# A change to a kernel

A Trainium2 kernel in Tile. Each change is traced through the code before it is run; then its result is given, and at the end why.

## The inputs

From the reference program:

~~~python
D_MODEL = 1024
BATCH = 1
SEQ = 1024
DEPTH = 1
DEC_BATCH = 8
DEC_SEQ = 8
PAST_LEN = 4096
PAGE_SIZE = 128
N_HEADS = 8
N_KV_HEADS = 2
HEAD_DIM = 64
GQA_GROUP = N_HEADS // N_KV_HEADS
IDX_HEADS = 8
IDX_DIM = 64
TOPK_MAX = 256
Q_BLOCK = 128
GLA_HEADS = 4
GLA_DK_TOT = D_MODEL // 2
GLA_DV_TOT = D_MODEL
GLA_DK = GLA_DK_TOT // GLA_HEADS
GLA_DV = GLA_DV_TOT // GLA_HEADS
GATE_RANK = 16
GATE_TAU = 16.0
GLA_CHUNK = 64
D_FF = 4 * D_MODEL
NORM_EPS = 1e-5
DN_ALPHA = (2 * DEPTH) ** 0.25
DN_BETA = (8 * DEPTH) ** -0.25
PROJ_SPLITS = (
    ('q_a', N_HEADS * HEAD_DIM),
    ('k_a', N_KV_HEADS * HEAD_DIM),
    ('v_a', N_KV_HEADS * HEAD_DIM),
    ('q_i', IDX_HEADS * IDX_DIM),
    ('k_i', IDX_DIM),
    ('w_i', IDX_HEADS),
    ('q_b', GLA_DK_TOT),
    ('k_b', GLA_DK_TOT),
    ('v_b', GLA_DV_TOT),
    ('g_b', GLA_DV_TOT),
    ('a_b', GATE_RANK),
    ('gate_a', D_MODEL),
    ('gate_b', D_MODEL),
)
kernel_name = 'dsa_gla_gated_hybrid_step'
def setup_inputs(seed: int = 0) -> dict:
    key = jax.random.key(seed)
    ks = jax.random.split(key, 24)
    f32 = jnp.float32
    n_pages = PAST_LEN // PAGE_SIZE
    used = DEC_BATCH * n_pages
    n_pool = used + max(1, used // 4)
    def nrm(k, shape, scale):
        return jax.random.normal(k, shape, f32) * scale
    page_table = jax.random.permutation(ks[0], n_pool)[:used].reshape(DEC_BATCH, n_pages).astype(jnp.int32)
    return {
        'x_prompt': nrm(ks[1], (BATCH, SEQ, D_MODEL), 1.0),
        'x_sample': nrm(ks[2], (DEC_BATCH, DEC_SEQ, D_MODEL), 1.0),
        'cache_k': nrm(ks[3], (DEPTH, n_pool, PAGE_SIZE, N_KV_HEADS, HEAD_DIM), 1.0),
        'cache_v': nrm(ks[4], (DEPTH, n_pool, PAGE_SIZE, N_KV_HEADS, HEAD_DIM), 1.0),
        'cache_kidx': nrm(ks[5], (DEPTH, n_pool, PAGE_SIZE, IDX_DIM), 1.0),
        'state_gla': nrm(ks[6], (DEPTH, DEC_BATCH, GLA_HEADS, GLA_DK, GLA_DV), 0.5),
        'page_table': page_table,
        'w_in': nrm(ks[7], (DEPTH, D_MODEL, D_IN), D_MODEL ** -0.5),
        'w_alpha2': nrm(ks[8], (DEPTH, GATE_RANK, GLA_DK_TOT), GATE_RANK ** -0.5),
        'b_alpha': nrm(ks[9], (DEPTH, GLA_DK_TOT), 0.1),
        'gla_norm_g': 1.0 + nrm(ks[10], (DEPTH, GLA_DV), 0.02),
        'w_attn_o': nrm(ks[11], (DEPTH, N_HEADS * HEAD_DIM, D_MODEL), (N_HEADS * HEAD_DIM) ** -0.5),
        'w_gla_o': nrm(ks[12], (DEPTH, GLA_DV_TOT, D_MODEL), GLA_DV_TOT ** -0.5),
        'w_out': nrm(ks[13], (DEPTH, D_MODEL, D_MODEL), DN_BETA * D_MODEL ** -0.5),
        'ln1_g': 1.0 + nrm(ks[14], (DEPTH, D_MODEL), 0.02),
        'ln1_b': nrm(ks[15], (DEPTH, D_MODEL), 0.02),
        'w_ff1': nrm(ks[16], (DEPTH, D_MODEL, D_FF), D_MODEL ** -0.5),
        'w_ff2': nrm(ks[17], (DEPTH, D_FF, D_MODEL), DN_BETA * D_FF ** -0.5),
        'ln2_g': 1.0 + nrm(ks[18], (DEPTH, D_MODEL), 0.02),
        'ln2_b': nrm(ks[19], (DEPTH, D_MODEL), 0.02),
    }
def setup_inputs(seed=0):
    import zlib
    import numpy as np
    out = dict(_drawn_inputs(seed))
    spreads = {}
    factors = {'gla_norm_g': 25.03,
     'ln1_g': 2.757,
     'ln1_b': 2.762,
     'ln2_g': 8.436,
     'ln2_b': 8.232,
     'cache_k': 3.815,
     'cache_v': 2.992,
     'cache_kidx': 3.147}
    for name, (base, spread) in spreads.items():
        noise = np.random.default_rng([zlib.crc32(name.encode()), seed]).standard_normal(out[name].shape)
        drawn = base * np.exp(spread * noise) if base else spread * noise
        out[name] = __import__('jax').numpy.asarray(drawn.astype(out[name].dtype))
    for name, factor in factors.items():
        out[name] = (out[name] * factor).astype(out[name].dtype)
    return out
~~~

## The kernel

This version passes the check below. Parts that the changes do not touch are left out, as marked.

~~~python
from collections import deque
from contextlib import ExitStack
import numpy as np
import concourse.bacc as bacc
import concourse.bass as bass
import concourse.tile as tile
from concourse import bass_utils, mybir
from concourse._compat import with_exitstack
from concourse.masks import make_identity
F32 = mybir.dt.float32
F32R = mybir.dt.float32r
BF = mybir.dt.bfloat16
# ... lines 13 to 41 left out
NRW = 6
# ... lines 43 to 92 left out
class Clock:
# ... lines 94 to 101 left out
        self.after = {}
# ... lines 103 to 107 left out
    def take(self, tile, name, tag, bufs):
        k = (name, self.seen.get((name, None), 0))
# ... lines 110 to 113 left out
        if self.uses:
            free = self.free.setdefault(tag, [0.0] * bufs)
            self.left[n] = (self.uses.get(k, 0), tag)
# ... lines 117 to 119 left out
            else:
                t = self.t["pe"] + 3.0
                self.owed[tag] = self.owed.get(tag, 0) + 1
# ... lines 123 to 125 left out
    def drop(self, n):
        k = self.key.get(n)
# ... lines 128 to 130 left out
        if n in self.left:
# ... lines 132 to 134 left out
            else:
                del self.left[n]
                if self.owed.get(tag, 0):
# ... lines 138 to 148 left out
    def ready(self, ap):
        name, lo, hi = self.span(ap)
        return max((t for a, b, t in self.written.get(name, ()) if a < hi and b > lo), default=0.0)
    def bank(self, tile):
# ... lines 153 to 155 left out
        i = min(free, key=lambda i: self.used.get(self.banks[i], 0.0))
        self.after[name] = self.used.get(self.banks[i], 0.0)
        self.banks[i] = name
    def cost(self, e, op, outs, ins):
# ... lines 160 to 167 left out
        if e == "dve":
            return 0.069 + n * {"reciprocal": 0.00625, "tensor_tensor_scan": 0.0021}.get(op, 0.00104) + 0.06 * (aps > 3)
# ... lines 170 to 187 left out
    def note(self, e, op, a, k):
        ap = [x for x in a if isinstance(x, bass.AP)]
        outs = [k[n] for n in ("out", "accum_out") if isinstance(k.get(n), bass.AP)]
        ins = [x for n, x in k.items() if n not in ("out", "accum_out") and isinstance(x, bass.AP)]
        if isinstance(k.get("out"), bass.AP):
# ... lines 193 to 199 left out
        start = max([self.t[e]] + [self.ready(x) for x in ins] + [self.after.get(x.tensor.name, 0.0) for x in outs])
        held = e in self.shared and self.locks(e, op, outs, ins)
# ... lines 202 to 205 left out
        if e == "act" and "dma" not in op:
            f = {AF.Ln: 1, AF.Sqrt: 2, AF.Exp: 0, AF.Tanh: 0}.get(a[2] if len(a) > 2 else k.get("func"), self.table)
# ... lines 208 to 213 left out
        if "dma" in op:
            x = outs[0]
            n = x.size() if callable(x.size) else x.size
            self.ring[e] = max(self.ring.get(e, 0.0), end + 0.6) + 4 * n / 360e3
# ... lines 218 to 220 left out
        lag = LAGS.get(e, LAG) + (POOLLAG * (end - start) if e == "pool" and "dma" not in op else 0.0)
        for x in ins + outs:
            name = x.tensor.name
            self.used[name] = max(self.used.get(name, 0.0), end + lag)
        for x in outs:
            name, lo, hi = self.span(x)
            w = [r for r in self.written.get(name, ()) if not (lo <= r[0] and r[1] <= hi)]
# ... lines 228 to 271 left out
        while not all(s.done for s in list(until)):
# ... lines 273 to 333 left out
def front(ph, tc, env, A, O):
# ... lines 335 to 394 left out
    live = []
    def task(gen):
        live[:] = [x for x in live if not x.done]
        live.append(order.add(gen, engines=(), at=len(live)))
        return gen
    def room(tag, n):
        if tag == "pg":
            return lambda: not clock.uses or sum(len(clock.free[t]) for t, _ in PGS) >= n
        return lambda: not clock.uses or len(clock.free.get(tag, range(99))) >= n
# ... lines 404 to 449 left out
    def w_get(i):
        w_ahead(min(i + (i not in env["alone"]), len(jobs) - 1))
        hs, ls = [], []
        for x in owed.pop(i, ()):
            force(x)
        for h, l, kn in wt.pop(i):
# ... lines 456 to 499 left out
    def gather():
        i, g = pieces.pop(0)
# ... lines 502 to 704 left out
    def idx_prompt():
# ... lines 706 to 714 left out
        for h in range(8):
            yield lambda: h in qis
            q = qis.pop(h)
# ... lines 718 to 747 left out
    def idx_sample():
# ... lines 749 to 802 left out
        for qq in range(4):
            rs = [], []
            for p in range(4):
# ... lines 806 to 811 left out
                kh, kl = raw.pop(n)
# ... lines 813 to 864 left out
    def va_job(w):
# ... lines 866 to 871 left out
        order.add(va_tail(vf.pop(0)), at=0)
# ... lines 873 to 892 left out
        def __init__(self, name, tiles, sign=0, cst_=None):
# ... lines 894 to 1246 left out
        at, kt = yield from quads(0)
# ... lines 1248 to 1341 left out
    units = [(qt, 2 * g + hp) for g in range(2) for qt in range(7, -1, -1) for hp in range(2)]
# ... lines 1343 to 1345 left out
    def loadq(i):
        if i < len(units):
            qt, hp = units[i]
# ... lines 1349 to 1365 left out
    def at_soft():
# ... lines 1367 to 1381 left out
        for i, (qt, hp) in enumerate(units):
            yield lambda: len(soft) < 2
            loadq(i + 2)
            q = qs.pop(i)
            g = hp // 2
            if i == len(units) // 2 - 2:
# ... lines 1388 to 1415 left out
            if i == len(units) - 1:
# ... lines 1417 to 1421 left out
    def at_pv():
# ... lines 1423 to 1450 left out
        for _ in units:
# ... lines 1452 to 1487 left out
            kv["pv"] = kv.get("pv", 0) + 1
# ... lines 1489 to 1507 left out
    def more_gates(n):
        for _ in range(n):
            if gates:
                f, i = gates.pop(0)
# ... lines 1512 to 1533 left out
        some = room("pg", OBROOM)
# ... lines 1535 to 1565 left out
    held = []
# ... lines 1567 to 1578 left out
    def gated_job(f):
        def run(w):
# ... lines 1581 to 1583 left out
            gt = gts.pop(f)
# ... lines 1585 to 1599 left out
    at = {}
# ... lines 1601 to 1618 left out
    def mix(i, w):
# ... lines 1620 to 1628 left out
        yield from mm3(ps, w[0], w[1], [x[0] for x in r], [x[1] for x in r])
        unpin(ps)
        g, t = gp.pop(i)
# ... lines 1632 to 1662 left out
        on = zt["on"]
        yield [rsum[0]]
        pm = bank("plm")[:, :384]
        pe.matmul(pm, on, rsum[0], start=True, stop=True)
# ... lines 1667 to 1719 left out
    def other(f):
        if f % 2 == 0:
            x_load(f + 2, 1)
        yield from project(f, 1, kept.pop(f))
# ... lines 1724 to 1788 left out
    order.add(at_load(), at=0)
# ... lines 1790 to 1798 left out
def back(ph, tc, env, A, O):
# ... lines 1800 to 1806 left out
    pgs = ph.enter_context(tc.tile_pool(name="bpg", bufs=1, reuse_waits="tile"))
# ... lines 1808 to 1822 left out
    for name, shape, dt, bufs in (("pg", [P, 2, 384], F32, NBP), ("cw", [P, 2, 512], F32, NCW), ("sm", [P, 384], F32, NBS), ("on", [P, P], F32, 1), ("ab", [P, 8], F32, 1),
                                  ("tall", [P, 4, TS], F32, 1), ("rcs", [P, 4], F32, 1), ("r3", [P, 8], F32, 2), ("msk", [P, 1024], BF, 3),
                                  ("aq", [P, 8, 16], F32R, 1), ("aqz", [P, 256], F32R, 2), ("amx", [P, 9], F32, 2),
                                  ("asm", [P, 8], F32, 2), ("asn", [P, TS], BF, 2), ("bw", [P, 2, 512], F32, NBW), ("rw", [P, 4, P], F32, NRW)):
        pgs.tile(shape, dt, name=f"first_{name}", tag=name, bufs=bufs)
    on = own("on", [P, P])
    pool.memset(on, 1.0 / 1024)
    eps = env["eps"]
    class Weights:
# ... lines 1832 to 1837 left out
        def load(self):
# ... lines 1839 to 1841 left out
            if self is W and 3 <= i < 6:
# ... lines 1843 to 1845 left out
            for k in range(0, 0 if rs else kt, 4):
                if self is V and clock.free.get("own msk", [0]):
                    r = clock.take(pgs.tile([P, 4, P], F32, name=f"{self.name}r{i}_{k}", tag="msk", bufs=3), f"{self.name}r{i}_{k}", "own msk", 3)
                else:
                    r = clock.take(pgs.tile([P, 4, P], F32, name=f"{self.name}r{i}_{k}", tag="rw", bufs=NRW), f"{self.name}r{i}_{k}", "brw", NRW)
# ... lines 1851 to 1868 left out
        def get(self, i, splits=1, raws=4):
            self.ahead(i, splits, raws)
            ts = self.t.pop(i)
            return [t[:, 0, k, :] for t in ts for k in range(4)], [t[:, 1, k, :] for t in ts for k in range(4)]
# ... lines 1873 to 1879 left out
    W = Weights("w", place)
# ... lines 1881 to 2037 left out
    def outputs(c, get, make, early=()):
# ... lines 2039 to 2046 left out
        for f in range(8):
# ... lines 2048 to 2051 left out
            w = get(f)
# ... lines 2053 to 2072 left out
    def project():
        for _ in range(4):
            W.load()
        outs = env["outs"]
        for i in range(4):
            W.ahead(i, 0, NRW)
            if i % 2 and len(outs) > 1:
                outs.pop(0)()
        for i, _ in enumerate(ln_rest(0, [x[:, i] for x in env["resid"][0] for i in range(2)], env["ln0"], 0, emit_h(0), 1)):
            if i == 8:
                outs.pop(0)()
# ... lines 2084 to 2113 left out
    def k_split(n):
        r = kraw.pop(n)
# ... lines 2116 to 2151 left out
    def at_scores():
# ... lines 2153 to 2157 left out
        for p in range(4):
            yield lambda: p in qzs
            qz = qzs.pop(p)
# ... lines 2161 to 2224 left out
    def at_values():
        for p in range(4):
# ... lines 2227 to 2243 left out
            for blk in range(8):
                n = p * 8 + blk
                r = vraw.pop(n)
# ... lines 2247 to 2291 left out
    def merge():
# ... lines 2293 to 2301 left out
        at = []
# ... lines 2303 to 2307 left out
        def split(f):
            g = gt.pop(f)[:, 0, :n2]
# ... lines 2310 to 2313 left out
        for f in range(8):
            yield V.landed(1 if f else 2)
            w = V.get(f, 1, 3)
# ... lines 2317 to 2327 left out
        yield from outputs(2, lambda f: V.get(8 + f, 1, 4), wide)
    def ff1_first(ws, c, a, more=None):
        n = CH[c][1]
        ps = [bank("pf1", True) for _ in ws]
        for ks in [[k] for k in range(KFIRST)] + [list(range(KFIRST, 8))]:
            if more and ks[-1] == 7:
                more()
            for f, w in enumerate(ws):
# ... lines 2336 to 2359 left out
        act.activation(t[:, 0, :n], r[:, :n], AF.Copy)
        sub(t[:, 1, :n], r[:, :n], f32(t[:, 0, :n]))
        a[f, c] = (t[:, 0, :n], t[:, 1, :n])
    def ff2_pair(ws, c, a, np_):
        n = CH[c][1]
        r = [a[k, c] for k in range(np_)]
        ps = [bank("pf2", True) for _ in ws]
        for ks in [[k] for k in range(np_)] if c else (range(np_ - 1), range(np_ - 1, np_)):
            for p, w in zip(ps, ws):
                if c:
                    yield [r[ks[0]][1]]
                yield from mm3(p[:, :n], w, r, ks)
        for f, p in enumerate(ps):
            unpin(p)
            ff2_out(p, f, c, True)
        yield ()
    def ff2_unit(w, f, c, a, np_, first):
        n = CH[c][1]
        ps = bank("pf2", True)
        yield from mm3(ps[:, :n], w, [a[k, c] for k in range(np_)])
        unpin(ps)
        return ff2_out(ps, f, c, first)
    def ff2_out(ps, f, c, first):
        n = CH[c][1]
        if first and f % 2 == 0 and c == 2:
            acc[f // 2, c] = page(f"acc{f}{c}", F32)
        o = acc[f // 2, c][:, f % 2, :n]
        if first and c == 2:
            h, l = hc[f, c]
            dve.scalar_tensor_tensor(o, f32(h), ALPHA, ps[:, :n], op0=OP.mult, op1=OP.add)
            dve.scalar_tensor_tensor(o, f32(l), ALPHA, o, op0=OP.mult, op1=OP.add)
        else:
            dve.tensor_tensor(o, o, ps[:, :n], op=OP.add)
        return o
    def emit_y(c):
        c0, n = CH[c]
        def emit(f, z, b):
            act.activation(z, z, AF.Identity, bias=b)
            sp.dma_start(O["yT"][f][:, c0:c0 + n], z)
            yield ()
        return emit
    plan = [((0, 1), k, 4) for k in range(0, 32, 4)] + [((2,), k, 8) for k in range(0, 32, 8)]
    first = []
    for cc, k0, np_ in plan:
        first.append(len(W.src))
        if cc == (2,) and k0 == 0:
            last_at = first[-1]
        for f in range(np_):
            W.add(A["wff1"][k0 + f], 8)
        for f in range(8):
            W.add(A["wff2"][f][:, k0:k0 + np_, :], np_)
    def feed():
        for i0, (cc, k0, np_) in zip(first, plan):
            a, z, s = {}, {c: [] for c in cc}, {}
            if k0 == 0:
                ws = {}
                for c in cc:
                    for f in range(np_ + 8):
                        if c == cc[0]:
                            ws[f] = W.get(i0 + f, 2 if c == 2 else 3 - f if f < 4 else min(2, np_ + 7 - f), NRW)
                        if c == 1 and f in (np_ + 3, np_ + 6):
                            W.ahead(i0 + np_ + 7, (f - np_) // 3, NRW)
                        w = ws[f] if c < cc[-1] else ws.pop(f)
                        if f < np_ == 4 and (c or f < NFIRST):
                            w4 = [w] if f == 0 else w4 + [w]
                            if f == (3 if c else NFIRST - 1):
                                yield from ff1_first(w4, c, a, None)
                        elif f < np_:
                            if f == 0:
                                yield lambda: (1, c) in normed
                            if k0 == 0 and c == 0:
                                W.ahead(i0 + f + 2, 0, NRW)
                            yield from ff1_unit(w, f, c, a)
                        elif f < np_ + 1 + (c < 2):
                            w3 = [w] if f == np_ else w3 + [w]
                        elif f == np_ + 1 + (c < 2):
                            yield from ff2_pair(w3 + [w], c, a, np_)
                        else:
                            yield from ff2_unit(w, f - np_, c, a, np_, True)
                flags.add("start")
# ... lines 2440 to 2446 stand in the diff
            if len(cc) > 1:
                units[1:3] = units[2:0:-1]
            ws = {}
            for f, c in units:
                    if f not in ws:
                        ws[f] = W.get(i0 + np_ + f, *((2, NRW) if cc == (2,) else ()))
                    w = ws[f] if c < cc[-1] else ws.pop(f)
                    n = CH[c][1]
                    final = c == 2 and k0 + np_ == 32
                    if final and f == 0:
                        norms.append(order.add(ln_last(c, z[c], 2, emit_y(c)), at=sum(not x.done for x in norms)))
                    if final and f == 6:
                        yield lambda: "shifted" in flags
                    z[c].append((yield from ff2_unit(w, f, c, a, np_, False)))
                    if k0 + np_ == 32 and not final:
                        if f == 0:
                            s[c] = small("ls")
                        if f < 7 or c < 2:
                            add(s[c][:, :n], z[c], f)
                        if f == 7:
                            norm(c, z[c], s[c][:, :n], 2, emit_y(c), 2)
    def main():
        yield from project()
        yield from feed()
    order.add(at_values(), margin=M_VA, slack=8.0)
    order.add(at_queries(), margin=M_SC)
    order.add(at_scores(), margin=M_SC, slack=8.0)
    order.add(merge(), margin=M_SD)
    order.add(main(), engines=())
    order.run(order.streams)
IN_COLS = {"q_a": 0, "k_a": 512, "v_a": 640, "q_i": 768, "k_i": 1280, "w_i": 1344, "q_b": 1352, "k_b": 1864,
           "v_b": 2376, "g_b": 3400, "a_b": 4424, "gate_a": 4440, "gate_b": 5464}
def arrange(inp):
    f = {k: np.asarray(v) for k, v in inp.items()}
    cont = np.ascontiguousarray
    x = np.concatenate([f["x_prompt"].reshape(TP, 1024), f["x_sample"].reshape(TS, 1024)], 0)
    w_in = f["w_in"][0]
    def fm(w, nk):
        return cont(w.reshape(nk, P, -1, P).transpose(2, 1, 0, 3))
    c = IN_COLS
    misc = np.zeros((1024, P), np.float32)
    misc[:, 0:64] = w_in[:, c["k_i"]:c["k_i"] + 64]
    misc[:, 64:80] = w_in[:, c["a_b"]:c["a_b"] + 16]
    misc[:, 96:104] = w_in[:, c["w_i"]:c["w_i"] + 8]
    cols = [w_in[:, c["q_i"]:c["q_i"] + 512], misc, w_in[:, c["k_a"]:c["k_a"] + 256], w_in[:, :512]]
    for h in range(4):
        cols += [w_in[:, c["q_b"] + 128 * h:c["q_b"] + 128 * (h + 1)], w_in[:, c["k_b"] + 128 * h:c["k_b"] + 128 * (h + 1)]]
    cols += [w_in[:, c["g_b"]:c["g_b"] + 1024], w_in[:, c["gate_a"]:]]
    a = {
        "xT": cont(x.T.reshape(KT, P, T)),
        "w1": fm(np.concatenate(cols, 1), 8),
        "wvb": cont(w_in[:, c["v_b"]:c["v_b"] + 1024].reshape(8, P, 4, 256).transpose(2, 1, 0, 3)),
        "wa2": cont(f["w_alpha2"][0]),
        "b_alpha": cont(f["b_alpha"][0].reshape(4, P).T),
        "gla_norm_g": cont(f["gla_norm_g"][0].reshape(2, P).T),
        "ln": cont(np.stack([f[n][0].reshape(8, P).T for n in ("ln1_g", "ln1_b", "ln2_g", "ln2_b")], 1)),
        "wao": fm(f["w_attn_o"][0], 4),
        "wgo": fm(f["w_gla_o"][0], 8),
        "wout": fm(f["w_out"][0], 8),
        "wff1": fm(f["w_ff1"][0], 8),
        "wff2": fm(f["w_ff2"][0], 32),
        "ciT": cont(f["cache_kidx"][0].reshape(NPOOL, 32, 4, 64).transpose(0, 3, 2, 1).reshape(NPOOL * 8, 1024)),
        "kT": cont(f["cache_k"][0].reshape(NPOOL, 32, 4, P).transpose(0, 3, 2, 1).reshape(NPOOL * P, P)),
        "vv": cont(f["cache_v"][0].reshape(NPOOL * 32, 512)),
        "state": cont(f["state_gla"][0][[0, 2, 4, 6, 1, 3, 5, 7]]),
        "page_table": cont(f["page_table"]),
        "page_rows": cont(f["page_table"].reshape(2, 2, 2, 32).transpose(1, 3, 2, 0).reshape(P, 2)),
    }
    return a
OUT = {"yT": (8, P, T), "kaT": (P, T), "vaT": (P, T), "kidxT": (64, T), "gla_p": (4, P, 256), "gla_s": (8, 4, P, 256)}
def build(arrays, uses):
    nc = bacc.Bacc("TRN2", target_bir_lowering=False, num_devices=1, dynamic_dma_scratch_size=SCRATCH)
    A = {k: nc.dram_tensor(k, v.shape, mybir.dt.from_np(v.dtype), kind="ExternalInput").ap() for k, v in arrays.items()}
    O = {k: nc.dram_tensor(k, s, F32, kind="ExternalOutput").ap() for k, s in OUT.items()}
    try:
        with tile.TileContext(nc) as tc:
            return nc, hybrid_step(tc, A, O, uses)
    except Counted as c:
        return None, c.args[0]
def kernel(**inputs):
    arrays = arrange(inputs)
    uses = build(arrays, {})[1]
    nc = build(arrays, uses)[0]
    r = bass_utils.run_bass_kernel_spmd(nc, [arrays], core_ids=[0]).results[0]
    return outputs(r)
def outputs(r):
    y = np.asarray(r["yT"]).reshape(1024, T).T
    k = np.asarray(r["kaT"]).T
    v = np.asarray(r["vaT"]).T
    i = np.asarray(r["kidxT"]).T
# ... lines 2537 to 2542 left out
~~~

## The check

Each version is built for the chip and then run in the instruction-level simulator with its race detector on. The run must end, and the outputs must be finite and agree with the reference within bounds. A version can fail by a data race, a semaphore race, a deadlock, NaN or inf, wrong values, a read of memory that it has not written, or a refusal by the build. The simulator fills memory that was never written with NaN and refuses most reads of bytes that still belong to an earlier tile. Tile gives a tile its slot at its first write; tiles of one tag take their slots in the order in which the code first writes them, while other ready work may be reordered; a deadlock over slots is found when the kernel is built.

## Change 1, to the kernel above

~~~diff
--- before.py
+++ after.py
@@ -2440,7 +2440,7 @@
                 continue
             else:
                 for f in range(np_):
-                    w = W.get(i0 + f, *((2, NRW) if cc == (2,) else ()))
+                    w = W.get(i0 + f, *((2, NRW) if cc == (2,) or f == np_ - 1 else ()))
                     for c in cc:
                         yield from ff1_unit(w, f, c, a)
             units = [(f, c) for f in range(8) for c in cc]
~~~

### Trace

1. There is one hunk, in `feed()`, in the `else` branch for plan entries with `k0 != 0`. The call `W.get(i0 + f, ...)` now gets `(2, NRW)` also when `f == np_ - 1`. For `cc == (0, 1)`, `np_ = 4`, so f = 3 changes from the defaults `splits=1, raws=4` to `2, 6`. For `cc == (2,)` nothing changes. The places touched are tag "rw" (`NRW = 6` slots of `[P, 4, P]`), tag "bw" (`NBW` slots of `[P, 2, 512]`), and the issue times of loads and splits. No shape, PSUM bank or operand changes.

2. Affected trips. `plan` has (0,1) entries at k0 = 0, 4, ..., 28. The entry k0 = 0 takes the other branch and ends in `continue`. So k0 = 4, ..., 28 are affected, seven calls. Each entry adds 4 + 8 = 12 W jobs, so with first index b the changed calls are `get(b + 12m + 3, 2, 6)` for m = 1 to 7.

3. Does the lookahead reach past the list? At m = 7 the call looks at b+87 and onwards. The entry's eight wff2 jobs are b+88 to b+95, and the (2,) entries follow with 16 jobs each. Two jobs ahead is b+89, and six raw tiles further are one-tile wff2 jobs, so at most about b+95. All exist, since `plan` is filled with `W.add` before `feed()` runs.

4. Does `get` return the right weight? `self.ahead(i, splits, raws)` runs first and then `self.t.pop(i)`. The pop is by the index i, so splitting i+1 and i+2 early does not alter which tiles are popped. The following `W.get(i0 + np_ + f)` at f = 0 and 1 pops jobs already split. The k0 = 0 branch does the same: `W.get(i0 + f, 2 if c == 2 else 3 - f ...)` runs deep and later calls ask for less. Values stay the same.

5. Split slots, taking one "bw" tile per four k (`t[:, 0, k, :]`, k in 0..3). A wff1 job with 8 k has two tiles and a wff2 job with `np_ = 4` one.
 - f = 0, 1, 2 (unchanged): the job and its successor, 2 + 2 = 4 tiles.
 - f = 3 before: 2 + 1 = 3. After: 2 + 1 + 1 = 4.
 - f = 0 of the second loop: jobs 0 and 1, already present.
 The peak of this stream is the same 4. At k0 = 0, `3 - f` at f = 0 asks for four wff1 jobs, 8 tiles, of which four are "bw" tiles, and `ws` keeps them for c = 1. The extra tile fits under demands W already makes.

6. Could the extra bw tile wait on matmuls not yet written? At the f = 3 call, `yield from ff1_unit(w, 2, c, a)` has finished for c = 0 and 1, so the readers of job 2's two tiles stand earlier in the code. `units[1:3] = units[2:0:-1]` makes the order (0,0), (1,0), (0,1), (1,1): jobs 0 and 1 are live together, which needed both split before as well. Within W this closes.

7. Raw slots, W alone. Up to six raw tiles are outstanding against six slots. `project()` calls `W.ahead(i, 0, NRW)` and the (2,) entries call `(2, NRW)`, so six is a depth the loader takes. A raw tile's reader is the split, made in index order. W alone closes.

8. Raw slots shared with V. `load` puts a V raw tile in "msk" (3 slots) if `clock.free.get("own msk", [0])` is truthy, else in "rw". `merge()` calls `V.get(f, 1, 3)` and later `V.get(8 + f, 1, 4)`. With W at 4 and V at 4, three of them in msk, rw would need 5 of 6. With W at 6 it can need 7. Does that close a cycle? A V load would wait for the oldest W raw tile to be released by its split. That split may be written later in the code, but it can still be scheduled unless it is itself behind work that the waiting V load holds up, such as the V split for its tile or a V matmul.

9. That cycle tested. `merge()` has `yield V.landed(1 if f else 2)` before its `V.get`, so V's split is not written until the clock counts the raw tile as landed, and other streams can write work meanwhile. For a tag with no free slot, `take` records `t = self.t["pe"] + 3.0` and `self.owed[tag]`, so overdraft is a handled case of the clock, not proof of hardware order. In the printed part of step 8's second phase, `outputs(2, ...)` calls `get(f)` with its waits in unseen lines. The body of `ahead`, and whether V shares "bw", are also left out. No cycle is shown; the margin does shrink from one spare slot to an overdraft of one if both streams peak together. Step 8's sum takes `raws` as tiles, which the left-out body does not confirm.

10. Do early DMAs read or overwrite anything wrong? The sources are `A["wff1"]` and `A["wff2"]`, ExternalInput tensors written by no instruction. The destinations are Tile-managed tiles, whose slot reuse waits for release, and the semaphores are Tile's. Moving a load earlier adds no unordered access and no unwritten read. The splits fill the same bw tiles before the matmuls read them.

11. Space: no `bufs` value or pool is changed, so SBUF and PSUM totals stay. Engines and dtypes of the splits are those used for every other job.

12. Weighing. Values, races, bounds and space close. The riskiest new access is the sixth outstanding W raw tile in "rw" while `merge()` loads V tiles; the nearest closing line is `yield V.landed(1 if f else 2)`, together with the in-order splits of W, and it covers only the first V phase. A slot deadlock found at build is the one live failure, possible but not shown. The forecast is a pass, with deadlock next.

Verdict before the run: it passes the check (chance of passing: 66 in 100).

### Result

The version deadlocked.

~~~text
DeadlockException: Deadlock detected!
Tile wr95_0_19280 (needed by I-19281, InstDMACopy from kernel.py::237) is waiting for a slot of tag 'rw' of pool 'bpg' (bufs=6); all of that tag's slots are held by vr13_4_19233, wr90_0_19078, wr91_0_19080, wr92_0_19274, wr93_0_19276, wr94_0_19278.
If the tiles on a line above must be live at the same time, raise bufs= for their tag or give some of them another tag.
  line 2529, in kernel: nc = build(arrays, uses)[0]
  line 2522, in build: with tile.TileContext(nc) as tc:
~~~

## Trying a fix

Steps 8 and 9 found this: W at six and one V tile make seven in `rw`. The message's holders are vr13_4 and wr90_0 to wr94_0; wr95_0 is the seventh. These W numbers fit the k0 = 28 call, so only its raw depth must shrink.

~~~diff
--- before.py
+++ after.py
@@ -2441,5 +2441,5 @@
             else:
                 for f in range(np_):
-                    w = W.get(i0 + f, *((2, NRW) if cc == (2,) or f == np_ - 1 else ()))
+                    w = W.get(i0 + f, *((2, NRW if k0 < 28 else 4) if cc == (2,) or f == np_ - 1 else ()))
                     for c in cc:
                         yield from ff1_unit(w, f, c, a)
~~~

At k0 = 28, two jobs ahead are still split, but four raw tiles, likely wr90_0 to wr93_0, plus vr13_4 fill five of six slots. The failing build got past the earlier six deep calls, whose code is unchanged, and `cc == (2,)` keeps NRW since its k0 stays below 28. The risk is later: the extra split shifts the order, and V could meet the (2, NRW) loads or lack a split slot. A pass is likelier. Chance of passing: 77 in 100.

The patched version passed the check.

The run confirms that depth 4 at k0 = 28 suffices and cures the fault for the check; the patched version was not run on a chip. "Steps 8 and 9 found this" is too kind: step 9 wrote "No cycle is shown". Tying the names to k0 = 28 guesses an unprinted first job index, and the four-tile count rests on the left-out body of `ahead`. That entry gives up the two added raws of lookahead and keeps the added split. At the other six calls W may still ask for all six slots, so there the pass rests on where V's loads fall.

## Why change 1 failed

Unsplit tiles that must be live together in one tag may not exceed its `bufs`, whichever stream loads them. The rule comes from the message and from the stated rule that a tile takes its slot at its first write. Which instruction closes the circle behind the holders is not named; likely their splits, or what those need, come after the waiting load. Before the change, the default `raws=4` at these calls left V room.

On a chip. The build stops while the instructions are being ordered, so no program exists and nothing reaches a chip.

The trace in hindsight. Step 8 reached the arithmetic: "With W at 6 it can need 7". Step 9 then let it go with "No cycle is shown" although it had itself called the clock's `owed` branch "not proof of hardware order". Step 8 followed only a V load that waits for W; in the message a W load, wr95_0, waits, and a V tile is among the holders. Step 12 named `yield V.landed(1 if f else 2)` as the nearest closing line. It stands only in the first V phase, as the step itself admits, and it governs when V's split is written, not whether W may fill the tag.

Step 7 speaks of W alone, and its "six is a depth the loader takes" rested on `project()` and the (2,) entries, where the company may differ. The new call sits in a (0,1) entry, which `main()` can write while `merge()` is still fetching V jobs. Step 3 had already taken the window "at most about b+95" at the last call. The patched version keeps depth six at the earlier six calls and passes, which fits a fault that needs both streams at once.

To carry over. When a prefetch depth is raised in a tag that a second interleaved stream also draws on, count the tiles of both streams that must be live together, at every trip where both can run, against the tag's `bufs`. A depth that passes where the other stream is idle is no evidence.
